# A change to a kernel

A Trainium2 kernel in raw Bass. Each change is traced through the code before it is run; then its result is given, and at the end why.

## The inputs

From the reference program:

~~~python
D_MODEL = 2048
BATCH = 1
SEQ = 256
DEPTH = 2
CHUNK = 64
QBLOCK = 128
N_MEM = 256
EPS = 1e-6
NEG = -1e30
FOX_HEADS = 8
FOX_HEAD_DIM = 128
FOX_WIDTH = FOX_HEADS * FOX_HEAD_DIM
MLA_HEADS = 8
MLA_NOPE = 128
MLA_ROPE = 64
MLA_V = 128
MLA_Q_RANK = 512
MLA_KV_RANK = 256
MLA_WIDTH = MLA_HEADS * MLA_V
ROPE_THETA = 10000.0
GLA_HEADS = 4
GLA_KEY_WIDTH = D_MODEL // 2
GLA_VAL_WIDTH = D_MODEL
GLA_DV = GLA_VAL_WIDTH // GLA_HEADS
GLA_GATE_RANK = 16
GLA_TAU = 16.0
MEM_HEADS = 4
MEM_HEAD_DIM = 128
MEM_WIDTH = MEM_HEADS * MEM_HEAD_DIM
EVEN_SIZES = (FOX_WIDTH, FOX_WIDTH, FOX_WIDTH, FOX_HEADS, FOX_WIDTH,
              MLA_Q_RANK, MLA_KV_RANK, MLA_ROPE, MLA_WIDTH,
              MEM_WIDTH, MEM_WIDTH)
ODD_SIZES = (GLA_KEY_WIDTH, GLA_KEY_WIDTH, GLA_VAL_WIDTH, GLA_GATE_RANK, GLA_VAL_WIDTH,
             MEM_WIDTH, MEM_WIDTH)
EVEN_IN = sum(EVEN_SIZES)
ODD_IN = sum(ODD_SIZES)
EVEN_MIX = FOX_WIDTH + MLA_WIDTH + MEM_WIDTH
N_EVEN = (DEPTH + 1) // 2
~~~

The reference program's inputs, by name, type and shape:

~~~text
x: float32 [1, 256, 2048]
mem: float32 [1, 256, 2048]
positions: int32 [1, 256]
e_norm_w: float32 [1, 2048]
e_w_in: float32 [1, 2048, 6984]
e_fox_b_f: float32 [1, 8]
e_mla_q_norm_w: float32 [1, 512]
e_mla_w_uq: float32 [1, 512, 1536]
e_mla_kv_norm_w: float32 [1, 256]
e_mla_w_ukv: float32 [1, 256, 2048]
e_mem_norm_w: float32 [1, 2048]
e_w_mem_kv: float32 [1, 2048, 1024]
e_w_out: float32 [1, 2560, 2048]
o_norm_w: float32 [1, 2048]
o_w_in: float32 [1, 2048, 7184]
o_gla_w_a2: float32 [1, 16, 1024]
o_gla_b_a: float32 [1, 1024]
o_gla_norm_w: float32 [1, 512]
o_mem_norm_w: float32 [1, 2048]
o_w_mem_kv: float32 [1, 2048, 1024]
o_w_out: float32 [1, 2560, 2048]
final_norm_w: float32 [2048]
~~~

## The kernel

This version passes the check below. Parts that the changes do not touch are left out, as marked.

~~~python
from contextlib import ExitStack
import numpy as np
import concourse.bass as bass
from concourse import mybir
F32 = mybir.dt.float32
F32R = mybir.dt.float32r
BF16 = mybir.dt.bfloat16
I32 = mybir.dt.int32
ALU = mybir.AluOpType
ACT = mybir.ActivationFunctionType
AX = mybir.AxisListType
P = 128
D = 2048
SEQ = 256
TT = SEQ // P
EPS = 1e-6
NEG = -1e30
FOX_H, MLA_H, MEM_H, GLA_H = 8, 8, 4, 4
HD = 128
ROPE = 64
QRANK, KVRANK = 512, 256
MLA_Q, MLA_KV = HD + ROPE, 2 * HD
GLA_DK, GLA_DV = 256, 512
GRANK = 16
TAU = 16.0
CHUNK = 64
MEMW = MEM_H * HD
FOXW = FOX_H * HD
MIX = 2560
MIX_KT = MIX // P
CKVW = KVRANK + ROPE + FOX_H
MQGA = MEMW + GRANK
MEM_T_CUT = (0, 2, 4, 8, 12, 16)
RING = 4
LAG = 4
PW = 512
E_FF = 3 * FOXW
E_FG = E_FF + FOX_H
E_CQ = E_FG + FOXW
E_CKV = E_CQ + QRANK
E_MG = E_CKV + KVRANK + ROPE
E_MQ = E_MG + MLA_H * HD
E_MEMG = E_MQ + MEMW
O_GA = 2 * GLA_H * GLA_DK + GLA_H * GLA_DV
O_GG = O_GA + GRANK
O_MQ = O_GG + GLA_H * GLA_DV
O_MEMG = O_MQ + MEMW
G_E, G_O, G_EM, G_OM, G_CQ, G_CKV, G_GLA, G_BA = 0, 16, 32, 48, 64, 68, 70, 74
G_COLS = 82
KR_AT = 3 * FOXW + QRANK + KVRANK
FF_AT = KR_AT + ROPE
KR_SCRATCH = FF_AT + FOX_H
MIX_FOX, MIX_MLA, MIX_MEM = 0, FOXW, 2 * FOXW
LAST = D // PW - 1
class Stream:
    def __init__(self, name, w, ktiles, slots, cols, act, ready=None):
        self.name, self.w, self.ktiles, self.slots, self.cols = name, w, ktiles, slots, cols
        self.act, self.ready = act, ready
        self.kc = len(ktiles)
        self.n = len(cols)
# ... lines 61 to 63 left out
    def tr(stage, js):
        return lambda c: [(stage, js[c]), (stage, js[c] + 1)]
# ... lines 66 to 91 left out
        x.chunk0, x.panel0 = chunk, panel
# ... lines 93 to 95 left out
STREAMS = plan_streams()
AT = {s.name: s for s in STREAMS}
CHUNKS = STREAMS[-1].chunk0 + STREAMS[-1].kc * STREAMS[-1].n
GATES = ("fg", "memg_e", "mg", "gg", "memg_o")
HEADS = ([("fox", h, 0) for h in range(FOX_H)] + [("mem", h, 0) for h in range(MEM_H)]
         + [("mla", h, 0) for h in range(MLA_H)] + [("mem", h, 1) for h in range(MEM_H)])
V_MEM0, V_MLA, V_MEM1 = FOX_H, FOX_H + MEM_H, FOX_H + MEM_H + MLA_H
NH = len(HEADS)
NORMS = ["mem", "x_e", "ckv", "cq", "x_o"] + [f"gla{i}" for i in range(GLA_H * TT)] + ["final"]
def plan_schedule():
    at = []
    def put(n, step, *arg):
        at.append((n, len(at), step, arg))
    def transposes(stage, js, first, per=2):
        for i, j in enumerate(js):
            put(first + i // per, "T", stage, j)
    def head(v, n, b=1, d=3, e=4):
        put(n, "A", v)
        put(n + b, "B", v)
        put(n + d, "D", v)
        put(n + e, "E", v)
# ... lines 117 to 122 left out
    for i in range(4):
        put(c + 8 + 2 * i, "sq", "x_e", i)
    for j in range(16):
        put(c + j // 2, "S", "x_e", j)
    for i in range(2):
        put(c + 3 + i, "mk", 0, i)
        put(c + 12 + i, "mk", 1, i)
    put(AT["fg"].chunk0 + 2, "trig")
    c = AT["cq"].chunk0
    for i in range(4):
        put(c + i, "ff", i)
    put(c + 4, "sq", "ckv")
    c = AT["mq_e"].chunk0
    put(c + 1, "sq", "cq")
    transposes("cq", range(4), c + 4)
    for v in range(FOX_H + MEM_H):
        head(v, c - 3 + 3 * v)
    c = AT["uq"].chunk0
    transposes("ckv", range(2), c)
    put(c + 1, "T", "mix_e", 0)
    transposes("mix_e", range(1, 8), c + 2)
    put(c + 5, "kr")
    transposes("mix_e", range(16, 20), c + 6)
    c = AT["out1_e"].chunk0
    for i in range(MLA_H):
        n = c + 1 + (5 * i + 1) // 2
        head(V_MLA + i, n)
        put(n + 6, "T", "mix_e", FOX_H + i)
    c = AT["out2_e"].chunk0
    for i in range(4):
        last = c + 4 * i + 3
        put(last + (i < 3), "sq", "x_o", i)
        transposes("x_o", range(4 * i, 4 * i + 4), last + 1)
    c = AT["memg_o"].chunk0
# ... lines 157 to 174 left out
SCHEDULE = plan_schedule()
def plan_banks():
    tp, sc = {}, {}
    def tp_use(*key):
        tp[key] = len(tp)
    def sc_use(*key):
        sc[key] = len(sc)
# ... lines 182 to 197 left out
TP, SC = plan_banks()
AFTER = {}
# ... lines 200 to 202 left out
BEFORE = [(step, arg) for n, step, arg in SCHEDULE if n < -LAG]
PANEL_OF = {s.chunk0 + s.kc * (i + 1) - 1: (s, i) for s in STREAMS for i in range(s.n)}
def lin(a, coef, q):
    return a if q is None else q * coef + a
def looped(s):
    if s.n < 6 or s.kc % 2:
        return 0, 0
    begin = 2 if s.name == "gqkv" else 1
    pairs = (s.n - 1 - begin) // 2
    first = s.chunk0 + begin * s.kc
    assert not [n for n in AFTER if first - LAG <= n < first + pairs * 2 * s.kc], s.name
    return begin, pairs
def build(nc, t_in, out):
    with ExitStack() as ctx:
        KB = 1024
        top = (nc.sbuf_base + 63) // 64 * 64
        def region(nbytes):
            nonlocal top
            at = top
            top += (nbytes + 63) // 64 * 64
            return at
        def place(name, shape, dt=F32, at=None):
            if at is None:
                at = region(int(np.prod(shape[1:])) * (2 if dt == BF16 else 4))
            return nc.alloc_sbuf_tensor_at(name, shape, dt, offset=at)
        xres = place("xres", [P, TT, D])
# ... lines 229 to 252 left out
        g_att = place("g_att", [P, 3, P], F32, s1 + 14 * KB)
# ... lines 254 to 306 left out
                          for i, n in enumerate("ab"))
        kr_a, kr_b = (place(f"kr_{n}", [P, ROPE // 2], F32, proj_at + (4096 + KR_SCRATCH + 64 * i) * 4)
                      for i, n in enumerate("ab"))
        c_zero = place("c_zero", [P, SEQ], BF16, c_at + KB)
        ga_t = place("ga_t", [GRANK, SEQ], F32, layer_0_at)
        reset = place("reset", [P, 2 * SEQ], BF16, s1 + 19 * KB)
        assert top <= nc.sbuf_usable_end, (top, nc.sbuf_usable_end)
        bank = [ctx.enter_context(nc.psum_tensor(f"bank{i}", [P, PW], F32)) for i in range(8)]
        acc = [bank[0:2], bank[2:4]]
        def tp(*key):
            return bank[4 + TP[key] % 2]
        def sc(*key):
            return bank[6 + SC[key] % 2]
        def sem(name):
            return ctx.enter_context(nc.semaphore(name))
        small_in, wa2_in, row_in, out_done = map(sem, ("small_in", "wa2_in", "row_in", "out_done"))
        mem_rows_in = [sem(f"mem_rows_in{i}") for i in range(4)]
        x_in = [sem(f"x_in{i}") for i in range(4)]
        mem_t_in = [sem(f"mem_t_in{i}") for i in range(len(MEM_T_CUT) - 1)]
        x_t_in = [sem(f"x_t_in{i}") for i in range(4)]
        staged_hi, staged_lo = sem("staged_hi"), sem("staged_lo")
        raw_in = [sem(f"raw_in{i}") for i in range(RING)]
        hi_ready, lo_ready = sem("hi_ready"), sem("lo_ready")
        chunk_used = sem("chunk_used")
        acc_free = [sem(f"acc_free{i}") for i in range(2)]
        tanh_ready = sem("tanh_ready")
        tp_ready = sem("tp_ready")
        tp_free = [sem(f"tp_free{i}") for i in range(2)]
        t_hi_ready = sem("t_hi_ready")
        score_ready, max_ready, exp_ready, out_ready = map(
            sem, ("score_ready", "max_ready", "exp_ready", "out_ready"))
        sc_free = [sem(f"sc_free{i}") for i in range(2)]
        consts_ready, masks_ready, sel_ready = sem("consts_ready"), sem("masks_ready"), sem("sel_ready")
        sq_ready, rms_ready = sem("sq_ready"), sem("rms_ready")
        angle_ready, trig_ready = sem("angle_ready"), sem("trig_ready")
        rope_k_ready, rope_q_ready = sem("rope_k_ready"), sem("rope_q_ready")
        fox_abs_ready, fox_exp_ready, c_ready = sem("fox_abs_ready"), sem("fox_exp_ready"), sem("c_ready")
        gla_log_ready, gla_cum_ready, gla_exp_ready = (
            sem("gla_log_ready"), sem("gla_cum_ready"), sem("gla_exp_ready"))
        gla_end_ready, gla_decay_ready = sem("gla_end_ready"), sem("gla_decay_ready")
        gla_q_ready, gla_att_ready = sem("gla_q_ready"), sem("gla_att_ready")
        gla_out_ready = sem("gla_out_ready")
        last_sum_ready, resid_ready = sem("last_sum_ready"), sem("resid_ready")
        final_sq_ready, mean_ready = sem("final_sq_ready"), sem("mean_ready")
        y_ready, left_ready, right_ready = sem("y_ready"), sem("left_ready"), sem("right_ready")
        gains_in = sem("gains_in")
        act_step, dve_step, pool_step = sem("act_step"), sem("dve_step"), sem("pool_step")
        def linker(eng, s):
            count = [0]
            def link(ins):
                count[0] += 1
                ins.then_inc(s, 1)
                eng.wait_ge(s, count[0])
            return link
        def wait_tp_free(eng, *key):
            eng.wait_ge(tp_free[TP[key] % 2], TP[key] // 2 + 1)
        def wait_evac(eng, name, i=None):
            s = AT[name]
            m = s.panel0 + (s.n - 1 if i is None else i)
            eng.wait_ge(acc_free[m % 2], 2 * (m // 2) + 2)
        def slot_of(stage, j):
            return {"cq": 16, "ckv": 12}.get(stage, 0) + j
        def region_of(stage):
            return 1 if stage in ("mem_o", "x_o", "mix_o") else 0
        S_ORDER = [arg for _, step, arg in SCHEDULE if step == "S"]
        S_INDEX = {key: i for i, key in enumerate(S_ORDER)}
        T_ORDER = [arg for _, step, arg in SCHEDULE if step == "T"]
        T_INDEX = {key: i for i, key in enumerate(T_ORDER)}
        def gain_of(stage, j):
            col = {"mem_e": G_EM, "mem_o": G_OM, "x_e": G_E, "x_o": G_O, "cq": G_CQ, "ckv": G_CKV}
            if stage in col:
                return gains[:, col[stage] + j:col[stage] + j + 1]
            if stage == "mix_o" and j < GLA_H * 4:
                return half_gla[:, j % 4:j % 4 + 1]
            return 0.5
        def source(stage, j, t):
            a, base = {"x_o": (xres, 0), "cq": (proj, 3 * FOXW), "ckv": (proj, 3 * FOXW + QRANK),
                       "mix_e": (gate[0], 0), "mix_o": (gate[1], 0)}[stage]
            return a[:, t, base + j * P:base + (j + 1) * P]
        def spans(v):
            if HEADS[v][0] == "mem":
                return [(0, 0, SEQ), (1, SEQ, SEQ)]
            return [(0, 0, P), (1, P, SEQ)]
        def blocks(v):
            return [(t, k) for t, _, n in spans(v) for k in range(n // P)]
        def depth(v):
            return 1 if v >= V_MEM1 else 2
        def buf(v, two, one):
            return two[v % 2] if v < V_MEM1 else one
        def p_of(v):
            return buf(v, p0, p1)
        def pt_of(v):
            return buf(v, pt0, pt1)
        def qk_of(v):
            return (qk0 if v < V_MEM1 else qk1)[v % 2]
        def values(v, k):
            kind, h, layer = HEADS[v]
            if kind == "fox":
                return proj[:, k, 2 * FOXW + h * HD:2 * FOXW + (h + 1) * HD]
            if kind == "mla":
                c = MLA_H * MLA_Q + h * MLA_KV + HD
                return proj[:, k, c:c + HD]
            return mv[layer][:, k, h * HD:(h + 1) * HD]
        def mix_col(v):
            kind, h, _ = HEADS[v]
            return {"fox": MIX_FOX, "mla": MIX_MLA, "mem": MIX_MEM}[kind] + h * HD
        gate_panels = [(s, i) for s in STREAMS if s.name in GATES for i in range(s.n)]
        gate_index = {(s.name, i): k for k, (s, i) in enumerate(gate_panels)}
        def gate_dst(s, i):
            layer = 0 if s.chunk0 < AT["mq_o"].chunk0 else 1
            c = {"fg": MIX_FOX, "mg": MIX_MLA, "memg_e": MIX_MEM, "gg": 0, "memg_o": MIX_MEM}[s.name] + i * PW
            return gate[layer][:, :, c:c + PW]
        def norm_of(s):
            return NORMS.index({"e_w_mem_kv": "mem", "o_w_mem_kv": "mem", "e_w_in": "x_e", "o_w_in": "x_o",
                                "e_ckv_ff": "x_e", "o_mq_ga": "x_o",
                                "e_mla_w_uq": "cq", "e_mla_w_ukv": "ckv"}[s.w])
        def copy_dst(s, i, t, q):
            w = s.cols[0][1]
            if s.name in ("mem_e", "mem_o"):
                layer = int(s.name == "mem_o")
                if i == 1:
                    return mv[layer][:, t, :]
                return mk[layer][:, t, :]
            if s.name in ("mq_e", "mq_o"):
                return mq[:, t, i * w:(i + 1) * w]
            base = {"fox": 0, "gqkv": 0, "uq": 0, "ukv": MLA_H * MLA_Q, "cq": 3 * FOXW,
                    "ckv": 3 * FOXW + QRANK}[s.name]
            return proj[:, t, bass.ds(lin(base + i * PW, 2 * PW, q), w)]
        def run_streams(eng, chunk, side_work, lag):
            def side(s, i, c, q):
                back = c - lag
                if q is None:
                    side_work(s.chunk0 + i * s.kc + back, None)
                elif back in (-1, s.kc - 1):
                    side_work(s.chunk0 + i * s.kc + back, q)
            for s in STREAMS:
                begin, pairs = looped(s)
                def panel(i, q):
                    for c in range(s.kc):
                        if lag:
                            side(s, i, c, q)
                        chunk(s, i, c, q)
                        if not lag:
                            side(s, i, c, q)
# ... lines 451 to 462 left out
        def chunk_no(s, i, c, q):
            return lin(s.chunk0 + i * s.kc + c, 2 * s.kc, q)
        def slot(ring, s, i, c):
            n, w = s.chunk0 + i * s.kc + c, s.cols[i][1]
            return ring[:, n % RING, 0:2 * w].rearrange("p (k n) -> p k n", k=2)
        block = ctx.enter_context(nc.Block())
        @block.sync
        def _(sp):
            def load_mem_t(i):
                k0, k1 = MEM_T_CUT[i], MEM_T_CUT[i + 1]
                sp.dma_start(mem_t[:, k0:k1, :],
                             t_in["mem_t"][P * k0:P * k1, :].rearrange("(k p) m -> p k m", p=P)
                             ).then_inc(mem_t_in[i], 16)
            def columns(dst, name, i, done):
                cols = slice(i * PW, (i + 1) * PW)
                sp.dma_start(dst[:, :, cols],
                             t_in[name][0, :, cols].rearrange("(t p) n -> p t n", p=P)).then_inc(done[i], 16)
            def load(s, i, c, q):
                n = s.chunk0 + i * s.kc + c
                if n >= RING:
                    sp.wait_ge(lo_ready, chunk_no(s, i, c, q) - RING + 1)
                c0, w = s.cols[i]
                kt = s.ktiles[c]
                src = t_in[s.w][0, kt * P:(kt + 2) * P, bass.ds(lin(c0, 2 * PW, q), w)]
                src = src.rearrange("(k p) n -> p k n", p=P)
                sp.dma_start(slot(raw, s, i, c), src).then_inc(raw_in[n % RING], 16)
            def side_work(n, q):
                if 0 <= n < len(MEM_T_CUT) - 2:
                    load_mem_t(n + 1)
                if 3 <= n < 7:
                    columns(mem_rows, "mem", n - 3, mem_rows_in)
                if 15 <= n < 19:
                    if n == 15:
                        sp.wait_ge(sq_ready, 1)
                    k0, k1 = 4 * (n - 15), 4 * (n - 14)
                    sp.dma_start(x_t[:, k0:k1, :], t_in["x_t"][P * k0:P * k1, :].rearrange("(k p) m -> p k m", p=P)
                                 ).then_inc(x_t_in[n - 15], 16)
                if 19 <= n < 23:
                    columns(xres, "x", n - 19, x_in)
                if n == 24:
                    sp.dma_start(pos_i[:, :], t_in["pos"]).then_inc(small_in, 16)
                    sp.dma_start(freq[:, :], t_in["freq"]).then_inc(small_in, 16)
                    sp.dma_start(fbias[:, :], t_in["e_fox_b_f"].rearrange("a h -> h a")).then_inc(small_in, 16)
                if n == AT["mq_o"].chunk0:
                    sp.wait_ge(score_ready, V_MLA)
                    sp.dma_start(wa2[:, :], t_in["o_gla_w_a2"][0]).then_inc(wa2_in, 16)
                if n == AT["out2_o"].chunk0 - 8:
                    sp.wait_ge(gla_out_ready, GLA_H * TT)
                    sp.dma_start(gain_row[:, :], t_in["final_norm_w"].partition_broadcast(P)).then_inc(row_in, 16)
# ... lines 512 to 521 left out
        def _(pool):
# ... lines 523 to 530 left out
            link(g.memset(fox_mask[:, :], 0.0))
            link(g.affine_select(out=fox_mask[:, :], in_=fox_mask[:, :], compare_op=ALU.is_ge, fill=NEG, base=0,
                                 pattern=[[-1, P]], channel_multiplier=1))
            link(g.memset(mla_mask[:, :], 0.0))
            link(g.memset(mla_mask[0:CHUNK, CHUNK:P], NEG))
            link(g.memset(gla_mask[:, :], 1.0))
            for r in range(0, P, CHUNK):
                link(g.affine_select(out=gla_mask[r:r + CHUNK, :], in_=gla_mask[r:r + CHUNK, :],
                                     compare_op=ALU.is_ge, fill=0.0, base=0, pattern=[[1, CHUNK]],
                                     channel_multiplier=-1))
            link(g.memset(sel_f[:, :], 0.0))
            for base in (0, -32):
                link(g.affine_select(out=sel_f[:, :], in_=sel_f[:, :], compare_op=ALU.not_equal, fill=1.0,
                                     base=base, pattern=[[-1, FOX_H]], channel_multiplier=1))
            g.memset(c_zero[:, :], 0.0).then_inc(masks_ready, 1)
            def norm(k, n, width, times=None):
                pool.wait_ge(sq_ready, k + 1)
                total = ssq[:, k, :, 0:1]
                if n == 4:
                    link(g.tensor_tensor(ntmp[:, :, 0:2], ssq[:, k, :, 0:2], ssq[:, k, :, 2:4], ALU.add))
                    link(g.tensor_tensor(ntmp[:, :, 2:3], ntmp[:, :, 0:1], ntmp[:, :, 1:2], ALU.add))
                    total = ntmp[:, :, 2:3]
                link(g.tensor_scalar(ntmp[:, :, 3:4], total, 1.0 / width, EPS, ALU.mult, ALU.add))
                link(g.tensor_tensor(rms[:, k, :], ntmp[:, :, 3], mhalf[:, :], ALU.pow))
                g.tensor_scalar(rms_half[:, k, :], rms[:, k, :], 0.5, 0.0, ALU.mult,
                                ALU.add).then_inc(rms_ready, 1)
            def rotate(dst1, dst2, x1, x2, c, s, a, b):
                link(g.tensor_tensor(a, x1, c, ALU.mult))
                link(g.tensor_tensor(b, x2, s, ALU.mult))
                link(g.tensor_tensor(dst1, a, b, ALU.subtract))
                link(g.tensor_tensor(a, x1, s, ALU.mult))
                link(g.tensor_tensor(b, x2, c, ALU.mult))
                return g.tensor_tensor(dst2, a, b, ALU.add)
# ... lines 564 to 607 left out
        def _(act):
            link = linker(act, act_step)
            a = nc.scalar
            a.dma_start(gains[:, :], t_in["gains"]).then_inc(gains_in, 16)
            def step_trig():
                act.wait_ge(angle_ready, 1)
                act.wait_ge(consts_ready, 1)
                a.activation(sin[:, :, :], t_ang[:, :, :], ACT.Sin)
                a.activation(cos[:, :, :], t_n[:, :, :], ACT.Sin, bias=half_pi[:, 0:1],
                             scale=-1.0).then_inc(trig_ready, 1)
            def split_hi(s, i, c, q):
                n = s.chunk0 + i * s.kc + c
                act.wait_ge(raw_in[n % RING], lin(16 * (n // RING + 1), 16 * 2 * s.kc // RING, q))
                if n >= RING:
                    act.wait_ge(chunk_used, chunk_no(s, i, c, q) - RING + 1)
                a.activation(slot(hi, s, i, c), slot(raw, s, i, c), ACT.Copy).then_inc(hi_ready, 1)
            def move_out(s, i, q):
                if s.name.startswith("out"):
                    return
                act.wait_ge(chunk_used, chunk_no(s, i, s.kc - 1, q) + 1)
                k = norm_of(s)
                act.wait_ge(rms_ready, k + 1)
                b = acc[(s.panel0 + i) % 2]
                w = s.cols[i][1]
                if s.name in GATES:
                    g = gate_index[s.name, i]
                    if g:
                        s1_, i1_ = gate_panels[g - 1]
                        wait_evac(act, s1_.name, i1_)
                    for t in range(TT):
                        a.activation(th[t][:, :], b[t][:, :], ACT.Tanh,
                                     scale=rms_half[:, k, t:t + 1]).then_inc(tanh_ready, 1)
                    return
                if s.name == "uq" and i == 0:
                    act.wait_ge(out_ready, FOX_H)
                for t in range(TT):
                    a.activation(copy_dst(s, i, t, q), b[t][:, 0:w], ACT.Copy,
                                 scale=rms[:, k, t:t + 1]).then_inc(acc_free[(s.panel0 + i) % 2], 1)
            def final_squares(j, t):
                k, count = NORMS.index("final"), TT * j + t
                if count:
                    act.wait_ge(final_sq_ready, count)
                a.activation(junk[:, :], xres[:, t, j * PW:(j + 1) * PW], ACT.Square,
                             accum_out=ssq[:, k, t, j:j + 1]).then_inc(final_sq_ready, 1)
            def squares(name, *part):
                k = NORMS.index(name)
                if name in ("cq", "ckv"):
                    wait_evac(act, name)
                    c, w = {"cq": (3 * FOXW, QRANK), "ckv": (3 * FOXW + QRANK, KVRANK)}[name]
                    act.wait_ge(sq_ready, k)
                    link(a.activation(junk[:, 0:w], proj[:, 0, c:c + w], ACT.Square, accum_out=ssq[:, k, 0, 0:1]))
                    a.activation(junk[:, 0:w], proj[:, 1, c:c + w], ACT.Square,
                                 accum_out=ssq[:, k, 1, 0:1]).then_inc(sq_ready, 1)
                    return
                src = mem_rows if name == "mem" else xres
                if name == "mem":
                    act.wait_ge(mem_rows_in[part[0]], 16)
                elif name == "x_e":
                    act.wait_ge(x_in[part[0]], 16)
                else:
                    wait_evac(act, "out2_e" if name == "x_o" else "out2_o", part[0])
                if k:
                    act.wait_ge(sq_ready, k)
                if name == "final":
                    for t in range(TT):
                        final_squares(part[0], t)
                    return
                for j in part:
                    for t in range(TT):
                        ins = a.activation(junk[:, :], src[:, t, j * PW:(j + 1) * PW], ACT.Square,
                                           accum_out=ssq[:, k, t, j:j + 1])
                        if (j, t) == (3, TT - 1):
                            ins.then_inc(sq_ready, 1)
                        else:
                            link(ins)
            def step_t(stage, j):
                u = TP["T", stage, j]
                act.wait_ge(tp_ready, u + 1)
                if stage == "mix_o" and j == 0:
                    act.wait_ge(sel_ready, 1)
                a.activation(act_hi[region_of(stage)][:, slot_of(stage, j), :], tp("T", stage, j)[:, 0:SEQ],
                             ACT.Copy, scale=gain_of(stage, j)).then_inc(t_hi_ready, 1)
            def step_s(stage, j):
                if S_INDEX[stage, j] == 0:
                    act.wait_ge(gains_in, 16)
                src = mem_t
                if stage == "x_e":
                    act.wait_ge(chunk_used, AT["mem_o"].chunk0)
                    act.wait_ge(x_t_in[j // 4], 16)
                    src = x_t
# ... lines 698 to 700 left out
                a.activation(act_hi[int(stage == "mem_o")][:, j, :], src[:, j, :], ACT.Copy,
                             scale=gain_of(stage, j)).then_inc(staged_hi, 1)
            def step_a(v):
                kind, h, _ = HEADS[v]
                scale = float((HD + ROPE) ** -0.5 if kind == "mla" else HD ** -0.5)
# ... lines 706 to 715 left out
                if ("Ar", v) in TP:
# ... lines 717 to 719 left out
                    a.activation(q_rot_t[h // 2 % 2][:, :], tp("Ar", v)[:, 0:SEQ], ACT.Copy,
                                 scale=scale).then_inc(tp_free[TP["Ar", v] % 2], 1)
            def step_b(v):
                act.wait_ge(max_ready, v + 1)
                d = depth(v)
                if v == V_MEM1:
                    act.wait_ge(out_ready, V_MLA)
                elif v >= d:
                    act.wait_ge(tp_ready, TP["D", v - d] + 1)
                for t, c, n in spans(v):
                    last = a.activation(p_of(v)[:, c:c + n], sc("B", v)[:, c:c + n], ACT.Exp,
                                        bias=neg_max[:, v, t:t + 1], accum_out=rsum[:, v, t:t + 1])
                last.then_inc(exp_ready, 1)
            def step_ff(part):
                if part == 0:
                    act.wait_ge(fox_abs_ready, 1)
                    a.activation(fs[:, :], fa[:, :], ACT.Exp, scale=-1.0).then_inc(fox_exp_ready, 1)
            def step_gz(h):
                u = TP["Gz", h]
                act.wait_ge(tp_ready, u + 1)
# ... lines 740 to 747 left out
                link(a.activation(g_a[:, :], g_z[:, :], ACT.Abs))
                link(a.activation(g_a[:, :], g_a[:, :], ACT.Exp, scale=-1.0))
                a.activation(g_a[:, :], g_a[:, :], ACT.Ln, bias=ones[:, 0:1]).then_inc(gla_log_ready, 1)
            def step_gd(h):
                act.wait_ge(gla_cum_ready, h + 1)
                a.activation(g_ep[:, :], g_cum[:, :], ACT.Exp, scale=1.0 / TAU)
                a.activation(g_en[:, :], g_cum[:, :], ACT.Exp, scale=-1.0 / TAU).then_inc(gla_exp_ready, 1)
                act.wait_ge(gla_end_ready, h + 1)
                a.activation(g_a[:, :], g_a[:, :], ACT.Exp, scale=1.0 / TAU).then_inc(gla_decay_ready, 1)
            def step_go(h, t):
                i = TT * h + t
                act.wait_ge(gla_out_ready, i + 1)
                act.wait_ge(sq_ready, NORMS.index("gla0") + i)
                a.activation(junk[:, :], sc("Go", h, t)[:, :], ACT.Square,
                             accum_out=ssq[:, NORMS.index("gla0") + i, 0, 0:1]).then_inc(sq_ready, 1)
            steps = {"T": step_t, "S": step_s, "A": step_a, "B": step_b, "ff": step_ff, "trig": step_trig, "Gz": step_gz,
                     "Gd": step_gd, "sq": squares, "G0": lambda h: step_go(h, 0), "G1": lambda h: step_go(h, 1)}
            def side_work(n, q):
                if n in PANEL_OF:
                    move_out(*PANEL_OF[n], q)
                if q is None:
                    for step, arg in AFTER.get(n, ()):
                        if step in steps:
                            steps[step](*arg)
            for step, arg in BEFORE:
                if step in steps:
                    steps[step](*arg)
            run_streams(act, split_hi, side_work, LAG)
            k = len(NORMS) - 1
            for t in range(TT):
                act.wait_ge(resid_ready, t + 1)
                final_squares(LAST, t)
                act.wait_ge(rms_ready, k + t + 1)
                act.wait_ge(y_ready, LAST + t + 1)
                a.activation(y[:, t, D // 2:D], y[:, t, D // 2:D], ACT.Copy,
                             scale=rms[:, k, t:t + 1]).then_inc(right_ready, 1)
        @block.vector
        def _(dve):
            link = linker(dve, dve_step)
            d = nc.vector
            def step_trig():
                dve.wait_ge(small_in, 16 * 3)
                dve.wait_ge(gains_in, 16)
                link(d.tensor_copy(pos_f[:, :], pos_i[:, :]))
                for t in range(TT):
# ... lines 793 to 808 left out
                d.scalar_tensor_tensor(t_n[:, :, :], t_ang[:, :, :], -1.0, t_ang[:, :, :], ALU.mult,
                                       ALU.max).then_inc(angle_ready, 1)
                d.tensor_scalar(half_gla[:, :], gains[:, G_GLA:G_GLA + 4], 0.5, None, ALU.mult).then_inc(sel_ready, 1)
            def split_lo(s, i, c, q):
                n = s.chunk0 + i * s.kc + c
                dve.wait_ge(hi_ready, chunk_no(s, i, c, q) + 1)
                if n >= RING:
                    dve.wait_ge(chunk_used, chunk_no(s, i, c, q) - RING + 1)
                d.tensor_tensor(slot(lo, s, i, c), slot(raw, s, i, c), slot(hi, s, i, c).bitcast(F32),
                                ALU.subtract).then_inc(lo_ready, 1)
            def move_out(s, i, q):
                m = (s.panel0 + i) % 2
                if s.name in GATES:
                    g = gate_index[s.name, i]
                    dst = gate_dst(s, i)
                    for t in range(TT):
                        dve.wait_ge(tanh_ready, TT * g + t + 1)
                        d.scalar_tensor_tensor(dst[:, t, :], th[t][:, :], 1.0, acc[m][t][:, :], ALU.add,
                                               ALU.mult).then_inc(acc_free[m], 1)
                elif (s.name, i) == ("out2_o", LAST):
                    return
                elif s.name.startswith("out"):
                    dve.wait_ge(chunk_used, chunk_no(s, i, s.kc - 1, q) + 1)
                    if s.name[3] == "2":
                        wait_evac(dve, s.name.replace("2", "1"), i)
                    for t in range(TT):
                        x = xres[:, t, i * PW:(i + 1) * PW]
                        d.tensor_tensor(x, acc[m][t][:, :], x, ALU.add).then_inc(acc_free[m], 1)
            def step_t(stage, j):
                r, at = region_of(stage), slot_of(stage, j)
                dve.wait_ge(t_hi_ready, T_INDEX[stage, j] + 1)
                d.scalar_tensor_tensor(act_lo[r][:, at, :], tp("T", stage, j)[:, 0:SEQ], gain_of(stage, j),
                                       act_hi[r][:, at, :].bitcast(F32), ALU.mult,
                                       ALU.subtract).then_inc(tp_free[TP["T", stage, j] % 2], 1)
            def step_s(stage, j):
                r, src = int(stage == "mem_o"), x_t if stage == "x_e" else mem_t
                dve.wait_ge(staged_hi, S_INDEX[stage, j] + 1)
                d.scalar_tensor_tensor(act_lo[r][:, j, :], src[:, j, :], gain_of(stage, j),
                                       act_hi[r][:, j, :].bitcast(F32), ALU.mult,
                                       ALU.subtract).then_inc(staged_lo, 1)
            def step_mk(layer, i):
                u = TP["mk", layer, i]
                dve.wait_ge(tp_ready, u + 1)
                d.tensor_copy(mkt[layer][:, 2 * i:2 * i + 2, :].rearrange("p h m -> p (h m)"),
                              tp("mk", layer, i)[:, :]).then_inc(tp_free[u % 2], 1)
            def step_kr():
                u = TP["kr",]
                dve.wait_ge(tp_ready, u + 1)
                d.tensor_copy(k_rot_t[:, :, :].rearrange("p z m -> p (z m)"),
                              tp("kr")[:, :]).then_inc(tp_free[u % 2], 1)
            def ff_abs():
                u = TP["ffT",]
                dve.wait_ge(tp_ready, u + 1)
                d.tensor_scalar(fz[:, :], tp("ffT")[0:FOX_H, 0:SEQ], fbias[:, 0:1], None,
                                ALU.add).then_inc(tp_free[u % 2], 1)
                dve.wait_ge(tp_free[u % 2], u // 2 + 1)
                d.scalar_tensor_tensor(fa[:, :], fz[:, :], -1.0, fz[:, :], ALU.mult,
                                       ALU.max).then_inc(fox_abs_ready, 1)
            def ff_series():
                dve.wait_ge(fox_exp_ready, 1)
                link(d.tensor_scalar(fa[:, :], fs[:, :], 2.0, None, ALU.add))
                link(d.reciprocal(fa[:, :], fa[:, :]))
                link(d.tensor_tensor(fs[:, :], fs[:, :], fa[:, :], ALU.mult))
                link(d.tensor_tensor(fa[:, :], fs[:, :], fs[:, :], ALU.mult))
                link(d.tensor_scalar(fp[:, :], fa[:, :], 1.0 / 17, None, ALU.mult))
            def ff_series_end():
                for odd in range(15, 1, -2):
                    link(d.scalar_tensor_tensor(fp[:, :], fp[:, :], 1.0 / odd, fa[:, :], ALU.add, ALU.mult))
                link(d.scalar_tensor_tensor(fp[:, :], fp[:, :], 1.0, fs[:, :], ALU.add, ALU.mult))
            def ff_sum():
# ... lines 879 to 889 left out
                d.tensor_copy(sel[:, :], sel_f[:, :]).then_inc(c_ready, 1)
            def step_b(v):
                dve.wait_ge(score_ready, v + 1)
                for t, c, n in spans(v):
                    last = d.tensor_reduce(neg_max[:, v, t:t + 1], sc("B", v)[:, c:c + n], AX.X, ALU.max,
                                           negate=True)
                last.then_inc(max_ready, 1)
            def step_d(v):
                u, n = TP["D", v], len(blocks(v)) * P
                dve.wait_ge(tp_ready, u + 1)
                if v >= depth(v):
                    dve.wait_ge(out_ready, v - depth(v) + 1)
                d.tensor_copy(pt_of(v)[:, 0:n], tp("D", v)[:, 0:n]).then_inc(tp_free[u % 2], 1)
            def step_e(v):
# ... lines 904 to 911 left out
                for t in range(TT):
                    g = gate[layer][:, t, c:c + HD]
                    last = d.scalar_tensor_tensor(g, sc("B", v)[:, t * P:(t + 1) * P], rinv[:, v, t:t + 1], g,
                                                  ALU.mult, ALU.mult)
                last.then_inc(sc_free[SC["B", v] % 2], 1)
            def step_ga_t():
                u = TP["gaT",]
                dve.wait_ge(tp_ready, u + 1)
                d.tensor_copy(ga_t[:, :], tp("gaT")[0:GRANK, 0:SEQ]).then_inc(tp_free[u % 2], 1)
                link(d.memset(reset[:, :], 1.0))
                link(d.memset(reset[:, :].rearrange("p (c k) -> p c k", k=CHUNK)[:, :, 0:1], 0.0))
                link(d.memset(g_att[CHUNK:P, 0:TT, 0:CHUNK], 0.0))
            def step_gz(h):
                dve.wait_ge(gla_log_ready, h + 1)
                link(d.scalar_tensor_tensor(g_z[:, :], g_z[:, :], 0.0, g_a[:, :], ALU.min, ALU.subtract))
                d.tensor_tensor_scan(g_cum[:, :], reset[:, :], g_z[:, :], 0.0, ALU.mult,
                                     ALU.add).then_inc(gla_cum_ready, 1)
                dve.wait_ge(gla_cum_ready, h + 1)
                cum = g_cum[:, :].rearrange("p (c k) -> p c k", k=CHUNK)
                d.tensor_tensor(g_a[:, :].rearrange("p (c k) -> p c k", k=CHUNK),
                                cum[:, :, CHUNK - 1:CHUNK].to_broadcast([P, 2 * SEQ // CHUNK, CHUNK]), cum,
                                ALU.subtract).then_inc(gla_end_ready, 1)
            def decay_of(kk, c):
                at = kk * SEQ + (c + 1) * CHUNK - 1
                return g_ep[:, at:at + 1]
# ... lines 937 to 951 left out
            def step_gk(h):
                u = TP["Gk", h]
                dve.wait_ge(tp_ready, u + 1)
                dve.wait_ge(gla_decay_ready, h + 1)
                link(d.tensor_tensor(g_a[:, :], tp("Gk", h)[:, :], g_a[:, :], ALU.mult))
                ke = g_a[:, :].rearrange("p (k c n) -> p k c n", k=2, n=CHUNK)
                kt = g_ke_t[:, :].rearrange("p (k c n) -> p k c n", k=2, n=CHUNK)
                d.tensor_copy(kt[:, :, 1, :], ke[:, :, 1, :])
                for kk in range(2):
                    d.tensor_scalar(kt[:, kk, 0, :], ke[:, kk, 0, :], decay_of(kk, 1), None, ALU.mult)
                d.tensor_tensor(g_en[:, :], tp("Gk", h)[:, :], g_en[:, :], ALU.mult).then_inc(tp_free[u % 2], 1)
            def step_ga(h):
                b = sc("Ga", h)[:, 0:TT * P].rearrange("p (t n) -> p t n", t=TT)
                dve.wait_ge(gla_att_ready, h + 1)
                for r in (0, CHUNK):
                    rows, cols = slice(r, r + CHUNK), slice(r, r + CHUNK)
                    d.tensor_tensor(g_att[rows, 0:TT, cols], b[rows, :, cols],
                                    gla_mask[rows, :].unsqueeze(1).to_broadcast([CHUNK, TT, CHUNK]), ALU.mult)
                d.tensor_copy(g_att[0:CHUNK, 0:TT, CHUNK:P], b[0:CHUNK, :, CHUNK:P])
                d.tensor_copy(g_att[:, TT, :], sc("Ga", h)[:, TT * P:(TT + 1) * P]).then_inc(sc_free[SC["Ga", h] % 2], 1)
            def step_go(h, t):
                i = TT * h + t
                k = NORMS.index("gla0") + i
                dve.wait_ge(rms_ready, k + 1)
                g = gate[1][:, t, h * GLA_DV:(h + 1) * GLA_DV]
                d.scalar_tensor_tensor(g, sc("Go", h, t)[:, :], rms[:, k, 0:1], g, ALU.mult,
                                       ALU.mult).then_inc(sc_free[SC["Go", h, t] % 2], 1)
            def step_y(i):
                cols = slice(i * PW, (i + 1) * PW)
                wait_evac(dve, "out2_o", i)
                dve.wait_ge(row_in, 16)
                for t in range(TT):
                    last = d.tensor_tensor(y[:, t, cols], xres[:, t, cols], gain_row[:, cols], ALU.mult)
                last.then_inc(y_ready, 1)
            steps = {"T": step_t, "S": step_s, "mk": step_mk, "kr": step_kr, "B": step_b, "D": step_d,
# ... lines 987 to 990 left out
            def side_work(n, q):
                if n in PANEL_OF:
                    move_out(*PANEL_OF[n], q)
                if q is None:
                    for step, arg in AFTER.get(n, ()):
                        if step in steps:
                            steps[step](*arg)
            for step, arg in BEFORE:
                if step in steps:
                    steps[step](*arg)
            run_streams(dve, split_lo, side_work, LAG)
            k, cols = len(NORMS) - 1, slice(LAST * PW, D)
            dve.wait_ge(final_sq_ready, TT * LAST)
            link(d.tensor_tensor(mean[:, :], ssq[:, k, :, 0], ssq[:, k, :, 1], ALU.add))
            link(d.scalar_tensor_tensor(mean[:, :], mean[:, :], EPS * D, ssq[:, k, :, 2], ALU.add, ALU.add))
            wait_evac(dve, "out1_o", LAST)
            for t in range(TT):
                dve.wait_ge(last_sum_ready, t + 1)
                x = xres[:, t, cols]
                d.tensor_tensor(x, acc[(AT["out2_o"].panel0 + LAST) % 2][t][:, :], x, ALU.add).then_inc(resid_ready, 1)
                dve.wait_ge(resid_ready, t + 1)
                d.tensor_tensor(y[:, t, cols], x, gain_row[:, cols], ALU.mult).then_inc(y_ready, 1)
                dve.wait_ge(final_sq_ready, TT * LAST + t + 1)
                d.tensor_scalar(mean[:, t:t + 1], ssq[:, k, t, LAST:LAST + 1], mean[:, t:t + 1], 1.0 / D, ALU.add,
                                ALU.mult).then_inc(mean_ready, 1)
                dve.wait_ge(rms_ready, k + t + 1)
                dve.wait_ge(y_ready, LAST + t + 1)
                d.tensor_scalar(y[:, t, 0:D // 2], y[:, t, 0:D // 2], rms[:, k, t:t + 1], None,
                                ALU.mult).then_inc(left_ready, 1)
        @block.tensor
        def _(pe):
            mm = nc.tensor.matmul
            pe.wait_ge(consts_ready, 1)
            def tr(dst, src):
                return nc.tensor.transpose(dst, src, ident[:, :])
            def take_tp(*key):
                u = TP[key]
                if u >= 2:
                    pe.wait_ge(tp_free[u % 2], u // 2)
                return tp(*key)
            def take_sc(*key):
                u = SC[key]
                if u >= 2:
                    pe.wait_ge(sc_free[u % 2], u // 2)
                return sc(*key)
            def project(s, i, c, q):
# ... lines 1037 to 1047 left out
                def product(t, c, j):
                    k = s.slots[c] + j
                    first, end = (c == 0 and j == 0), (c == s.kc - 1 and j == 1)
                    wh, wl = slot(hi, s, i, c)[:, j, :], slot(lo, s, i, c)[:, j, :]
                    xh = act_hi[s.act][:, k, t * P:(t + 1) * P]
                    xl = act_lo[s.act][:, k, t * P:(t + 1) * P]
                    o = acc[m % 2][t][:, 0:w]
                    mm(o, xh, wh, start=first, stop=False)
                    mm(o, xh, wl, start=False, stop=False)
                    return mm(o, xl, wh, start=False, stop=end)
# ... lines 1058 to 1068 left out
                last.then_inc(chunk_used, 1)
            def step_t(stage, j):
                b = take_tp("T", stage, j)
                if stage == "x_o":
# ... lines 1073 to 1075 left out
                if stage == "mix_e":
                    v = (j if j < FOX_H else V_MLA + j - FOX_H if j < 16 else V_MEM0 + j - 16)
                    pe.wait_ge(sc_free[SC["B", v] % 2], SC["B", v] // 2 + 1)
                if stage == "mix_o" and j < 16:
                    for t in range(TT):
                        u = SC["Go", j // 4, t]
                        pe.wait_ge(sc_free[u % 2], u // 2 + 1)
                if stage == "mix_o" and j >= 16:
                    u = SC["B", V_MEM1 + j - 16]
                    pe.wait_ge(sc_free[u % 2], u // 2 + 1)
                for t in range(TT):
                    last = tr(b[:, t * P:(t + 1) * P], source(stage, j, t))
                last.then_inc(tp_ready, 1)
            def pe_wait_resid(j):
                wait_evac(pe, "out2_e", j // 4)
            def step_mk(layer, i):
                b = take_tp("mk", layer, i)
                wait_evac(pe, "mem_o" if layer else "mem_e", 0)
                for h in range(2):
                    for t in range(TT):
                        c = (2 * i + h) * HD
                        last = tr(b[:, h * SEQ + t * P:h * SEQ + (t + 1) * P], mk[layer][:, t, c:c + HD])
                last.then_inc(tp_ready, 1)
            def step_ff(part):
                if part:
                    return
                b = take_tp("ffT")
                wait_evac(pe, "ckv")
                for t in range(TT):
                    last = tr(b[0:FOX_H, t * P:(t + 1) * P], proj[:, t, FF_AT:FF_AT + FOX_H])
                last.then_inc(tp_ready, 1)
            def step_kr():
                b = take_tp("kr")
                pe.wait_ge(rope_k_ready, 1)
                for z in range(2):
                    for t in range(TT):
                        last = tr(b[:, z * SEQ + t * P:z * SEQ + (t + 1) * P],
                                  k_rot[:, t, z, :, :].rearrange("p z d -> p (z d)"))
                last.then_inc(tp_ready, 1)
            def step_a(v):
                kind, h, layer = HEADS[v]
                b = take_tp("A", v)
# ... lines 1118 to 1124 left out
                else:
                    wait_evac(pe, "mq_o" if layer else "mq_e")
                    q, k = (mq, h * HD), None
                for t in range(TT):
# ... lines 1129 to 1133 left out
                if ("Ar", v) in TP:
# ... lines 1135 to 1138 left out
                    last.then_inc(tp_ready, 1)
            def step_b(v):
                kind, h, layer = HEADS[v]
                b = take_sc("B", v)
# ... lines 1143 to 1165 left out
            def step_d(v):
                b = take_tp("D", v)
                pe.wait_ge(exp_ready, v + 1)
                for i in range(len(blocks(v))):
                    last = tr(b[:, i * P:(i + 1) * P], p_of(v)[:, i * P:(i + 1) * P])
                last.then_inc(tp_ready, 1)
            def step_e(v):
                wait_tp_free(pe, "D", v)
                b, bl = sc("B", v), blocks(v)
                for i, (t, k) in enumerate(bl):
                    last = mm(b[:, t * P:(t + 1) * P], pt_of(v)[:, i * P:(i + 1) * P], values(v, k),
                              start=(k == 0), stop=(i + 1 == len(bl) or bl[i + 1][0] != t))
                last.then_inc(out_ready, 1)
            def step_ga_t():
                b = take_tp("gaT")
                wait_evac(pe, "mq_o")
                for t in range(TT):
                    last = tr(b[0:GRANK, t * P:(t + 1) * P], mq[:, t, MEMW:MQGA])
                last.then_inc(tp_ready, 1)
            def step_gz(h):
                b = take_tp("Gz", h)
                wait_tp_free(pe, "gaT")
                pe.wait_ge(wa2_in, 16)
                for kk in range(2):
                    c = h * GLA_DK + kk * P
                    last = mm(b[:, kk * SEQ:(kk + 1) * SEQ], wa2[:, c:c + P], ga_t[:, :], start=True, stop=True)
                last.then_inc(tp_ready, 1)
            def step_gqk(step, h, base):
                b = take_tp(step, h)
                wait_evac(pe, "gqkv", 2)
                wait_evac(pe, "gqkv", 3)
                for kk in range(2):
                    for t in range(TT):
                        c = base + h * GLA_DK + kk * P
                        last = tr(b[:, kk * SEQ + t * P:kk * SEQ + (t + 1) * P], proj[:, t, c:c + P])
                last.then_inc(tp_ready, 1)
# ... lines 1202 to 1217 left out
            def step_g0(h):
                at = 2 * GLA_H * GLA_DK + h * GLA_DV
                b = take_sc("Go", h, 0)
                wait_evac(pe, "gqkv", 6)
                wait_evac(pe, "gqkv", 7)
                pe.wait_ge(sc_free[SC["Ga", h] % 2], SC["Ga", h] // 2 + 1)
                mm(b[:, :], g_att[:, 0, :], proj[:, 0, at:at + GLA_DV], start=True,
                   stop=True).then_inc(gla_out_ready, 1)
            def step_g1(h):
                at = 2 * GLA_H * GLA_DK + h * GLA_DV
                b = take_sc("Go", h, 1)
                mm(b[:, :], g_att[:, TT, :], proj[:, 0, at:at + GLA_DV], start=True, stop=False)
                mm(b[:, :], g_att[:, 1, :], proj[:, 1, at:at + GLA_DV], start=False,
                   stop=True).then_inc(gla_out_ready, 1)
# ... lines 1232 to 1236 left out
            def side_work(n, q):
                if q is None:
                    for step, arg in AFTER.get(n, ()):
                        if step in steps:
                            steps[step](*arg)
# ... lines 1242 to 1245 left out
WEIGHTS = ["x", "mem", "e_w_in", "e_fox_b_f", "e_mla_w_uq", "e_mla_w_ukv", "e_w_mem_kv", "e_w_out",
           "o_w_in", "o_gla_w_a2", "o_w_mem_kv", "o_w_out", "final_norm_w"]
def kernel(**inputs):
# ... lines 1249 to 1251 left out
    def columns(name):
        return np.asarray(inputs[name])[0].reshape(-1, P).T
# ... lines 1254 to 1258 left out
    arrays["mem_t"] = np.ascontiguousarray(arrays["mem"][0].T)
    def packed(name, *cols):
        return np.ascontiguousarray(np.concatenate([arrays[name][:, :, c:c + n] for c, n in cols], axis=2))
    arrays["e_ckv_ff"] = packed("e_w_in", (E_CKV, KVRANK + ROPE), (E_FF, FOX_H))
# ... lines 1263 to 1266 left out
    t_in = {name: nc.dram_tensor(f"in_{name}", a.shape, mybir.dt.from_np(a.dtype), kind="ExternalInput").ap()
            for name, a in arrays.items()}
    out = nc.dram_tensor("out_0", (1, SEQ, D), F32, kind="ExternalOutput").ap()
# ... lines 1270 to 1273 left out
~~~

## The check

Each version is built for the chip and then run in the instruction-level simulator with its race detector on. The run must end, and the outputs must be finite and agree with the reference within bounds. A version can fail by a data race, a semaphore race, a deadlock, NaN or inf, wrong values, a read of memory that it has not written, or a refusal by the build. The simulator fills memory that was never written with NaN and refuses most reads of bytes that still belong to an earlier tile.

## Change 1, to the kernel above

~~~diff
--- before.py
+++ after.py
@@ -136,7 +136,7 @@
     put(c + 1, "sq", "cq")
     transposes("cq", range(4), c + 4)
     for v in range(FOX_H + MEM_H):
-        head(v, c - 3 + 3 * v)
+        head(v, c - 3 + 3 * v, b=1 + (v == 0))
     c = AT["uq"].chunk0
     transposes("ckv", range(2), c)
     put(c + 1, "T", "mix_e", 0)
@@ -319,6 +319,7 @@
             return bank[6 + SC[key] % 2]
         def sem(name):
             return ctx.enter_context(nc.semaphore(name))
+        gains_in = sem("gains_in")
         small_in, wa2_in, row_in, out_done = map(sem, ("small_in", "wa2_in", "row_in", "out_done"))
         mem_rows_in = [sem(f"mem_rows_in{i}") for i in range(4)]
         x_in = [sem(f"x_in{i}") for i in range(4)]
@@ -349,7 +350,6 @@
         last_sum_ready, resid_ready = sem("last_sum_ready"), sem("resid_ready")
         final_sq_ready, mean_ready = sem("final_sq_ready"), sem("mean_ready")
         y_ready, left_ready, right_ready = sem("y_ready"), sem("left_ready"), sem("right_ready")
-        gains_in = sem("gains_in")
         act_step, dve_step, pool_step = sem("act_step"), sem("dve_step"), sem("pool_step")
         def linker(eng, s):
             count = [0]
@@ -543,7 +543,7 @@
                 link(g.affine_select(out=sel_f[:, :], in_=sel_f[:, :], compare_op=ALU.not_equal, fill=1.0,
                                      base=base, pattern=[[-1, FOX_H]], channel_multiplier=1))
             g.memset(c_zero[:, :], 0.0).then_inc(masks_ready, 1)
-            def norm(k, n, width, times=None):
+            def norm(k, n, width):
                 pool.wait_ge(sq_ready, k + 1)
                 total = ssq[:, k, :, 0:1]
                 if n == 4:
@@ -665,7 +665,7 @@
                 elif name == "x_e":
                     act.wait_ge(x_in[part[0]], 16)
                 else:
-                    wait_evac(act, "out2_e" if name == "x_o" else "out2_o", part[0])
+                    wait_evac(act, "out2_e", part[0])
                 if k:
                     act.wait_ge(sq_ready, k)
                 if name == "final":
@@ -760,8 +760,9 @@
                 act.wait_ge(sq_ready, NORMS.index("gla0") + i)
                 a.activation(junk[:, :], sc("Go", h, t)[:, :], ACT.Square,
                              accum_out=ssq[:, NORMS.index("gla0") + i, 0, 0:1]).then_inc(sq_ready, 1)
-            steps = {"T": step_t, "S": step_s, "A": step_a, "B": step_b, "ff": step_ff, "trig": step_trig, "Gz": step_gz,
-                     "Gd": step_gd, "sq": squares, "G0": lambda h: step_go(h, 0), "G1": lambda h: step_go(h, 1)}
+            steps = {"T": step_t, "S": step_s, "A": step_a, "B": step_b, "ff": step_ff, "trig": step_trig,
+                     "Gz": step_gz, "Gd": step_gd, "sq": squares,
+                     "G0": lambda h: step_go(h, 0), "G1": lambda h: step_go(h, 1)}
             def side_work(n, q):
                 if n in PANEL_OF:
                     move_out(*PANEL_OF[n], q)
@@ -968,7 +969,8 @@
                     d.tensor_tensor(g_att[rows, 0:TT, cols], b[rows, :, cols],
                                     gla_mask[rows, :].unsqueeze(1).to_broadcast([CHUNK, TT, CHUNK]), ALU.mult)
                 d.tensor_copy(g_att[0:CHUNK, 0:TT, CHUNK:P], b[0:CHUNK, :, CHUNK:P])
-                d.tensor_copy(g_att[:, TT, :], sc("Ga", h)[:, TT * P:(TT + 1) * P]).then_inc(sc_free[SC["Ga", h] % 2], 1)
+                d.tensor_copy(g_att[:, TT, :],
+                              sc("Ga", h)[:, TT * P:(TT + 1) * P]).then_inc(sc_free[SC["Ga", h] % 2], 1)
             def step_go(h, t):
                 i = TT * h + t
                 k = NORMS.index("gla0") + i
@@ -1006,8 +1008,8 @@
             wait_evac(dve, "out1_o", LAST)
             for t in range(TT):
                 dve.wait_ge(last_sum_ready, t + 1)
-                x = xres[:, t, cols]
-                d.tensor_tensor(x, acc[(AT["out2_o"].panel0 + LAST) % 2][t][:, :], x, ALU.add).then_inc(resid_ready, 1)
+                x, total = xres[:, t, cols], acc[(AT["out2_o"].panel0 + LAST) % 2][t]
+                d.tensor_tensor(x, total[:, :], x, ALU.add).then_inc(resid_ready, 1)
                 dve.wait_ge(resid_ready, t + 1)
                 d.tensor_tensor(y[:, t, cols], x, gain_row[:, cols], ALU.mult).then_inc(y_ready, 1)
                 dve.wait_ge(final_sq_ready, TT * LAST + t + 1)
~~~

### Trace

1. The diff, hunk by hunk.
 - `plan_schedule`: step "B" of head 0 moves from `n + 1` to `n + 2`, where n = c - 3 and c = `AT["mq_e"].chunk0`. It touches `sc("B", 0)`, `p_of(0)`, `neg_max`, and the counts of `score_ready`, `max_ready` and `exp_ready`.
 - `gains_in` is created first instead of near the end of the semaphores.
 - `norm` on Pool loses the parameter `times`.
 - `squares` on ScalarE: the wait in the last branch becomes `wait_evac(act, "out2_e", part[0])` for both "x_o" and "final". It guards `xres` through `acc_free`.
 - The `steps` dict is rewrapped, and so is the `tensor_copy` in `step_ga`.
 - VectorE tail: the name `total` stands for the accumulator bank.

2. Head 0, order of bank use. Before: A at c-3, B at c-2, D at c, E at c+1. After: B at c-1, the rest unchanged. Head 1 has A at c, B at c+1, D at c+3, E at c+4. Does any "B" or "D" change its rank? The scores run B0 (c-1), B1 (c+1), B2 (c+4), as before. In the transpose group A0 is at c-3 and D0 at c. The "cq" transposes start at c+4. The body of `plan_banks` is partly left out, but it is filled by `tp[key] = len(tp)` and `sc[key] = len(sc)`, and both banks and waits derive from the same dicts. No printed score user falls between c-2 and c-1.

3. Head 0, could the engines wait in a ring? PE runs B0 after chunk c-1. VectorE runs its B0 before `split_lo` of chunk c+3, because the lag is 4, and waits `score_ready` 1. PE needs only chunks up to c-1 for that, and those splits are earlier in VectorE's program. ScalarE then waits `max_ready` 1 and increments `exp_ready`. PE's D0 after chunk c waits `exp_ready` 1, which needs no chunk beyond c. If c-1 ends a panel, `move_out` precedes the step on ScalarE and waits `chunk_used` up to c, which PE increments before its own side work. The ring does not form.

4. Head 0, buffers. `p_of(0)` is `p0[0]`; its reader D0 waits `exp_ready` 1, and head 2's exp waits `TP["D", 0] + 1` on `tp_ready`. Head 2's scores reuse bank 6 only after `pe.wait_ge(sc_free[u % 2], u // 2)` with u = 2, that is 1, given by E0 at c+1. Those waits are counts, not positions, so the shift leaves them true. The assert in `looped` is satisfied too: a looped range is at least two panels of chunks long and cannot fit between c-3 and c, which both already hold steps.

5. `gains_in` is still created once, before `a.dma_start(gains[:, :], ...)` increments it by 16, and the waits stay `>= 16`. Only its place among the semaphores moves; the number of semaphores is the same.

6. `norm` without `times`: the printed body never reads `times`. The callers stand in left-out lines, so whether one passes a fourth argument cannot be seen; an argument nobody reads gives no ground for a verdict.

7. `squares("final", i)`: is this branch ever run? The tail runs `final_squares(LAST, t)` only, and VectorE has `dve.wait_ge(final_sq_ready, TT * LAST)`, which is 6 with LAST = 3. Only `final_squares` increments `final_sq_ready`, so panels 0, 1 and 2 must come from `squares("final", i)` in the schedule. Its exact positions are in left-out lines of `plan_schedule`.

8. What does ScalarE wait for there now? `wait_evac(act, "out2_e", i)` asks for `acc_free[m % 2] >= 2 * (m // 2) + 2` with m a panel of layer 0. By the end of layer 1 that count was passed long ago, so the wait opens at once. `act.wait_ge(sq_ready, k)` with k = `NORMS.index("final")` = 5 + 8 = 13 counts the GLA squares, which finish before the output projection's out2_o panels. Inside `final_squares` the wait is on `final_sq_ready`, ScalarE's own count. None of the three names the layer-1 residual.

9. Who writes the bytes read? ScalarE reads `xres[:, t, j * PW:(j + 1) * PW]`. VectorE writes them in `move_out` for out2_o panel j: `d.tensor_tensor(x, acc[m][t][:, :], x, ALU.add).then_inc(acc_free[m], 1)`. That increment was exactly what the removed wait on "out2_o" met.

10. Does the chunk ring order the pair anyway? Let L be the last chunk of panel j. VectorE runs `move_out` for L before `split_lo` of L+4. ScalarE reaches side work n after `split_hi` of n+3, which waits `chunk_used >= n`, so chunk n-1 is used and `split_lo` of n-1 is complete. VectorE is a strict FIFO, as the Trainium skill's tensor-engine page states, but this proves the add only if n-1 >= L+4, that is n >= L+5. For panel 2 that means a step at or after L+5. The out2 panel length printed for layer 0 is four chunks (`last = c + 4 * i + 3`), with the x_o squares at L+1 or L. If out2_o has the same length, the final chunk of the kernel is L+4, so no scheduled place for panel 2 reaches L+5.

11. Is there another link for panel 2? `acc_free` of panel 2 would hold back a PE panel two later, but panel 3 is the last, and panel 3 uses the other pair of banks. ScalarE's `move_out` returns at once for `out...`. `resid_ready` and `y_ready` are awaited only in the tail, after these squares. So nothing printed orders the ScalarE read of panel 2 after the VectorE add. At L+1 panels 0 and 1 have the same gap: there `chunk_used` shows PE done with the panel, not VectorE's add.

12. What would be seen? The ScalarE read and the VectorE write of the same `xres` bytes run on two engines; the Trainium skill's architecture page says engines run in parallel and are ordered only through semaphores. If the square runs early it sums the stream before the layer-1 output is added, spoiling `ssq` and the final norm. The values would be finite, and the unordered pair is met before the output is compared.

13. The rest. `total` indexes the same bank `[t]`, and `total[:, :]` is the same operand; in that tail VectorE still waits `last_sum_ready`. The name shadows nothing there. The `steps` dict has the same keys, and the copy in `step_ga` keeps its increment.

14. Weighing: the head-0 shift closes on counted waits, and the other edits except one change no access. The altered wait in `squares` leaves the final squares on `xres` unordered against VectorE's out2_o residual add, at least for panel 2. The one reservation is the left-out position of these steps and the length of out2_o panels. Forecast: the race detector reports the `xres` pair first; wrong values would come behind it.

Verdict before the run: it fails with a data race (chance of passing: 4 in 100).

### Result

The version failed with a data race.

~~~text
RaceCondition: Single-core race (core 0)
WRITE(xres_49) without proper synchronization with prior op READ(xres_49) which is Activation instruction #706, but this WRITE is only synchronized with Activation instructions through #705.
Prior Instruction I-3098 : ACT Activation wait:S[sq_ready]>=13 out=[dt.bfloat16@junk_101_set:[[512, 128], [1, 512]], dt.float32@ssq_117_set+104:[[112, 128], [1, 1]]] in=[dt.float32@xres_49_set:[[4096, 128], [1, 512]], 0, 1, 0] func=ActivationFunctionType.Square  update:S[final_sq_ready]++1
Current Instruction I-5063 : DVE TensorTensor wait:S[acc_free0]>=50 out=[dt.float32@xres_49_set:[[4096, 128], [1, 512]]] in=[dt.float32@bank0_set:[[512, 128], [1, 512]], dt.float32@xres_49_set:[[4096, 128], [1, 512]]] op=AluOpType.add  update:S[acc_free0]++1
~~~

## Trying a fix

Steps 7 to 11 of the trace found this fault. Activation #706 is the `Square` on `xres_49`, and its wait on `acc_free` now names "out2_e". The message's writer is VectorE's residual add, whose increment of `acc_free0` nobody on ScalarE awaits. The wait must name "out2_o" for "final".

~~~diff
--- before.py
+++ after.py
@@ -666,5 +666,5 @@
                     act.wait_ge(x_in[part[0]], 16)
                 else:
-                    wait_evac(act, "out2_e", part[0])
+                    wait_evac(act, "out2_e" if name == "x_o" else "out2_o", part[0])
                 if k:
                     act.wait_ge(sq_ready, k)
~~~

With the layer-1 name back, each final square of panels 0 to 2 waits for both adds of its own out2_o panel, so the read follows the write. The wait is the one of the passing kernel and cannot newly deadlock. The remaining risk is a fault the race hid, mainly the later step "B" of head 0, whose bank and buffer order rests on counted waits that hold as traced. Chance of passing: 95 in 100.

The patched version passed the check.

The run confirms that the restored line orders the squares of "final" behind the out2_o adds; the check reported no second fault, and the patched version was not run on a chip. This cures the fault and adds no more order than the passing kernel had. It gives up the shortened wait alone. The later step "B" of head 0 and the other edits passed together, none tested by itself. The printed lines show no second place to mend.

## Why change 1 failed

The Trainium skill's architecture page gives the rule: engines run in parallel, and unsynchronised access to the same memory is a real hazard. A chip could square the stream before the last partial sum and spoil the final norm (not run). Before the change, the name "out2_o" for "final" protected the read: it made ScalarE wait for a count that only the adds of that same panel complete.

The trace in hindsight. Steps 7 to 9 decided it: the final squares' three waits, none on the residual add.

Step 12 is loose in "before the layer-1 output is added": the lost wait leaves exposed only the `out2_o` part; `out1_o` goes into `xres` by its own earlier add.

Step 10's bound n >= L+5 recounts correctly, but the four-chunk `out2_o` panels and the position of the final squares rest on left-out lines. So does step 8's "finish before the output projection". Step 11 extended the gap to panels 0 and 1 at L+1; the message shows panel 0, since its square writes `ssq` at offset 104, which is 13 * 8, and reads `xres` at offset 0; it says nothing of panels 1 and 2.

The patched version still has the head-0 shift and the `norm` signature, so the doubts in steps 2 to 6 are settled for the check.

To carry over. When a conditional stream name inside a semaphore wait is reduced to one name, list every caller of that branch and compute whether the count it now waits for is raised by the write it then reads. A count that an earlier layer has already met does not order a read behind a later write.
